# A change to a kernel

A Trainium2 kernel in Tile for eight cores. Each change is traced through the code before it is run; then its result is given, and at the end why.

## The reference

~~~python
import jax
import jax.numpy as jnp
from jax import lax
import numpy as np
D_MODEL = 1024
BATCH = 1
SEQ = 2048
DEPTH = 1
CHUNK = 64
N_META = 16
HEAD_DIM = 64
N_Q_HEADS = 16
N_KV_HEADS = 2
Q_PER_KV = N_Q_HEADS // N_KV_HEADS
ATTN_WIDTH = N_Q_HEADS * HEAD_DIM
KV_WIDTH = N_KV_HEADS * HEAD_DIM
WINDOW = 128
WINDOW_CHUNKS = WINDOW // CHUNK
ROT_DIM = HEAD_DIM // 4
ROPE_THETA = 500000.0
POOL_WINDOWS = (2, 4, 8, 16)
N_POOL_GROUPS = len(POOL_WINDOWS)
POOL_WIDTH = D_MODEL
POOL_GROUP_DIM = POOL_WIDTH // N_POOL_GROUPS
MIX_WIDTH = ATTN_WIDTH + POOL_WIDTH
SPLIT_SIZES = (ATTN_WIDTH, KV_WIDTH, KV_WIDTH, ATTN_WIDTH, POOL_WIDTH, POOL_WIDTH)
IN_WIDTH = sum(SPLIT_SIZES)
SPLIT_POINTS = tuple(int(s) for s in np.cumsum(SPLIT_SIZES)[:-1])
EPS = 1e-6
NEG_INF = -1e30
kernel_name = "hymba_swa_sink_pool_hybrid"
def rms_norm(x, gain):
    xf = x.astype(jnp.float32)
    y = xf * lax.rsqrt(jnp.mean(xf * xf, axis=-1, keepdims=True) + EPS)
    return (y * gain.astype(jnp.float32)).astype(x.dtype)
def partial_rotary(x, pos):
    half = ROT_DIM // 2
    inv_freq = ROPE_THETA ** (-jnp.arange(half, dtype=jnp.float32) * (2.0 / ROT_DIM))
    ang = pos.astype(jnp.float32)[:, None] * inv_freq[None, :]
    cos = jnp.cos(ang)[None, :, None, :]
    sin = jnp.sin(ang)[None, :, None, :]
    xr = x[..., :ROT_DIM].astype(jnp.float32)
    x1, x2 = xr[..., :half], xr[..., half:]
    rot = jnp.concatenate([x1 * cos - x2 * sin, x2 * cos + x1 * sin], axis=-1)
    return jnp.concatenate([rot.astype(x.dtype), x[..., ROT_DIM:]], axis=-1)
def sink_attention(q, k, v, valid, sinks):
    s = jnp.einsum("bnqhgd,bnkhd->bnhgqk", q, k, preferred_element_type=jnp.float32)
    s = s.astype(jnp.float32) * (HEAD_DIM ** -0.5)
    s = jnp.where(valid[None, :, None, None, None, :], s, NEG_INF)
    sink = sinks.astype(jnp.float32).reshape(N_KV_HEADS, Q_PER_KV)[None, None, :, :, None, None]
    m = jnp.maximum(jnp.max(s, axis=-1, keepdims=True), sink)
    p = jnp.exp(s - m)
    denom = jnp.sum(p, axis=-1, keepdims=True) + jnp.exp(sink - m)
    p = (p / denom).astype(v.dtype)
    return jnp.einsum("bnhgqk,bnkhd->bnqhgd", p, v)
def chunked_window_attention(q, k, v, sinks):
    b, L = q.shape[0], q.shape[1]
    n_chunks = (L - N_META) // CHUNK
    q = q.reshape(b, L, N_KV_HEADS, Q_PER_KV, HEAD_DIM)
    q_meta, q_real = q[:, :N_META], q[:, N_META:]
    k_meta, k_real = k[:, :N_META], k[:, N_META:]
    v_meta, v_real = v[:, :N_META], v[:, N_META:]
    o_meta = sink_attention(q_meta[:, None], k_meta[:, None], v_meta[:, None],
                            jnp.ones((1, N_META), dtype=bool), sinks)[:, 0]
    q_c = q_real.reshape(b, n_chunks, CHUNK, N_KV_HEADS, Q_PER_KV, HEAD_DIM)
    k_c = k_real.reshape(b, n_chunks, CHUNK, N_KV_HEADS, HEAD_DIM)
    v_c = v_real.reshape(b, n_chunks, CHUNK, N_KV_HEADS, HEAD_DIM)
    chunk_idx = jnp.arange(n_chunks)
    meta_shape = (b, n_chunks, N_META, N_KV_HEADS, HEAD_DIM)
    k_parts = [jnp.broadcast_to(k_meta[:, None], meta_shape)]
    v_parts = [jnp.broadcast_to(v_meta[:, None], meta_shape)]
    valid_parts = [jnp.ones((n_chunks, N_META), dtype=bool)]
    for shift in range(WINDOW_CHUNKS - 1, -1, -1):
        pad = ((0, 0), (shift, 0), (0, 0), (0, 0), (0, 0))
        k_parts.append(jnp.pad(k_c, pad)[:, :n_chunks])
        v_parts.append(jnp.pad(v_c, pad)[:, :n_chunks])
        valid_parts.append(jnp.broadcast_to((chunk_idx >= shift)[:, None], (n_chunks, CHUNK)))
    k_win = jnp.concatenate(k_parts, axis=2)
    v_win = jnp.concatenate(v_parts, axis=2)
    valid = jnp.concatenate(valid_parts, axis=1)
    o_real = sink_attention(q_c, k_win, v_win, valid, sinks)
    o_real = o_real.reshape(b, n_chunks * CHUNK, N_KV_HEADS, Q_PER_KV, HEAD_DIM)
    o = jnp.concatenate([o_meta, o_real], axis=1)
    return o.reshape(b, L, ATTN_WIDTH)
def multiscale_pool_mixer(u, w_pool, pool_scale):
    b, L = u.shape[0], u.shape[1]
    uf = u.astype(jnp.float32).reshape(b, L, N_POOL_GROUPS, POOL_GROUP_DIM)
    cs = jnp.pad(jnp.cumsum(uf, axis=1), ((0, 0), (1, 0), (0, 0), (0, 0)))
    t = jnp.arange(L)
    means = []
    for g, w in enumerate(POOL_WINDOWS):
        lo = jnp.maximum(t + 1 - w, 0)
        csg = cs[:, :, g]
        win_sum = csg[:, 1:] - csg[:, lo]
        count = (t + 1 - lo).astype(jnp.float32)[None, :, None]
        means.append(win_sum / count)
    pooled = jnp.stack(means, axis=2) - uf
    mixed = jnp.einsum("blgc,gcd->blgd", pooled, w_pool.astype(jnp.float32))
    return (mixed.reshape(b, L, POOL_WIDTH) * pool_scale.astype(jnp.float32)).astype(u.dtype)
def setup_float32(seed: int = 0) -> dict:
    key = jax.random.key(0)
    ks = jax.random.split(key, 9)
    f32 = jnp.float32
    x = jax.random.normal(ks[0], (BATCH, SEQ, D_MODEL), f32)
    meta_tokens = jax.random.normal(ks[1], (N_META, D_MODEL), f32)
    norm_gain = 1.0 + 0.02 * jax.random.normal(ks[2], (DEPTH, D_MODEL), f32)
    w_in = jax.random.normal(ks[3], (DEPTH, D_MODEL, IN_WIDTH), f32) * (D_MODEL ** -0.5)
    attn_sinks = jax.random.normal(ks[4], (DEPTH, N_Q_HEADS), f32)
    w_pool = jax.random.normal(ks[5], (DEPTH, N_POOL_GROUPS, POOL_GROUP_DIM, POOL_GROUP_DIM), f32) * (POOL_GROUP_DIM ** -0.5)
    pool_scale = 1.0 + 0.1 * jax.random.normal(ks[6], (DEPTH, POOL_WIDTH), f32)
    w_out = jax.random.normal(ks[7], (DEPTH, MIX_WIDTH, D_MODEL), f32) * (MIX_WIDTH ** -0.5)
    final_norm_gain = 1.0 + 0.02 * jax.random.normal(ks[8], (D_MODEL,), f32)
    return {"x": x, "meta_tokens": meta_tokens, "norm_gain": norm_gain, "w_in": w_in,
            "attn_sinks": attn_sinks, "w_pool": w_pool, "pool_scale": pool_scale,
            "w_out": w_out, "final_norm_gain": final_norm_gain}
def reference_float32(x, meta_tokens, norm_gain, w_in, attn_sinks, w_pool, pool_scale, w_out, final_norm_gain):
    b = x.shape[0]
    meta = jnp.broadcast_to(meta_tokens[None].astype(x.dtype), (b, N_META, D_MODEL))
    h = jnp.concatenate([meta, x], axis=1)
    L = h.shape[1]
    pos = jnp.arange(L, dtype=jnp.int32)
    for layer in range(DEPTH):
        z = rms_norm(h, norm_gain[layer])
        proj = jnp.einsum("bld,de->ble", z, w_in[layer])
        q, k, v, g_attn, u_pool, g_pool = jnp.split(proj, SPLIT_POINTS, axis=-1)
        q = partial_rotary(q.reshape(b, L, N_Q_HEADS, HEAD_DIM), pos)
        k = partial_rotary(k.reshape(b, L, N_KV_HEADS, HEAD_DIM), pos)
        v = v.reshape(b, L, N_KV_HEADS, HEAD_DIM)
        o_attn = chunked_window_attention(q, k, v, attn_sinks[layer])
        o_pool = multiscale_pool_mixer(u_pool, w_pool[layer], pool_scale[layer])
        gated = jnp.concatenate([jax.nn.silu(g_attn) * o_attn, jax.nn.silu(g_pool) * o_pool], axis=-1)
        h = h + jnp.einsum("ble,ed->bld", gated, w_out[layer])
    return rms_norm(h, final_norm_gain)[:, N_META:]
_drawn_inputs = setup_float32
def setup_float32(seed=0):
    import zlib
    import numpy as np
    out = dict(_drawn_inputs(seed))
    spreads = {}
    factors = {'meta_tokens': 2.77, 'norm_gain': 5.472, 'attn_sinks': 8.0, 'final_norm_gain': 2.996}
    for name, (base, spread) in spreads.items():
        noise = np.random.default_rng([zlib.crc32(name.encode()), seed]).standard_normal(out[name].shape)
        drawn = base * np.exp(spread * noise) if base else spread * noise
        out[name] = jnp.asarray(drawn.astype(out[name].dtype))
    for name, factor in factors.items():
        out[name] = (out[name] * factor).astype(out[name].dtype)
    return out
def setup_inputs():
    return {k: jnp.asarray(v).astype(jnp.bfloat16) for k, v in setup_float32(0).items()}
def reference(**inputs):
    out = reference_float32(**{k: v.astype(jnp.float32) for k, v in inputs.items()})
    return jax.tree.map(lambda v: v.astype(jnp.bfloat16), out)
~~~

## The kernel

This version passes the check below.

~~~python
import numpy as np
import ml_dtypes
from concourse import mybir, bass
from concourse.libnrt import PhysicalAddress
import concourse.libnrt as libnrt
BF = mybir.dt.bfloat16
F32 = mybir.dt.float32
ALU = mybir.AluOpType
ACTF = mybir.ActivationFunctionType
AX = mybir.AxisListType
E = mybir.EngineType
EPS = 1e-6
NC_ = 352
KH, KQ, KM = 0, 64, 320
ZH, ZQ, ZM, ZN = 0, 64, 320, 384
NS = 128
def input_shard_spec():
    return {}
def core_table():
    half = 8
    inv = 500000.0 ** (-np.arange(half, dtype=np.float64) * (2.0 / 16))
    tab = np.zeros((8, 128, 2 * NC_), np.float32)
    stab = np.zeros((8, 128, NS + 2), np.float32)
    for r in range(8):
        pos = np.zeros(NC_)
        pos[KQ:KM] = 16 + 256 * r + np.arange(256)
        pos[KH:KQ] = (16 + 256 * r - 64 + np.arange(64)) if r else np.arange(64) % 16
        pos[KM:KM + 16] = np.arange(16)
        ang = pos[None, :] * inv[:, None]
        C = np.ones((128, NC_))
        S = np.zeros((128, NC_))
        for kv in range(2):
            b = kv * 64
            C[b:b + 8] = np.cos(ang)
            C[b + 8:b + 16] = np.cos(ang)
            S[b:b + 8] = -np.sin(ang)
            S[b + 8:b + 16] = np.sin(ang)
        tab[r, :, 0:NC_] = C
        tab[r, :, NC_:2 * NC_] = S
        sel = np.zeros((128, NS))
        for j in range(64):
            sel[j if r else 64 + j % 16, j] = 1.0
        for j in range(16):
            for w in range(2):
                sel[64 + j, 64 + 32 * w + j] = 1.0
        stab[r, :, 0:NS] = sel
        stab[r, :, NS + 1] = 1.0
        if r == 0:
            stab[r, 0:64, NS] = -1e30
            stab[r, 0:64, NS + 1] = -3.0
    return tab.astype(ml_dtypes.bfloat16), stab.astype(ml_dtypes.bfloat16)
CW = {}
ROT = [i + 8 if i < 8 else (i - 8 if i < 16 else i) for i in range(32)]
def const_table():
    parts = []
    off = 0
    def add(name, arr):
        nonlocal off
        CW[name] = (off, arr.shape[1])
        off += arr.shape[1]
        parts.append(arr)
    p = np.arange(128)
    selm = np.zeros((128, 32))
    selm[:, 0:16] = 1.0
    add("selm", selm)
    mask8 = np.zeros((128, 8, 64))
    for pp in range(128):
        mask8[pp, pp % 8, :] = 1.0
    add("mask8", mask8.reshape(128, 512))
    for n in (32,):
        add(f"fold{n}", (p[:, None] % n == p[None, :n]).astype(np.float32))
    return np.concatenate(parts, axis=1).astype(ml_dtypes.bfloat16)
def target_of(arm, r0=0):
    return PhysicalAddress.from_phys(
        libnrt.logical_to_physical_core_id(arm.logical - arm.logical % 8 + r0, arm.node_id_4), node_id=arm.node_id_4
    )
def arrivals(arm):
    tot = 0
    for r in range(1, 8):
        a = target_of(arm, r)
        tot += bin(libnrt.get_dma_mask_from_physical(a.phys, arm.pa.phys)).count("1")
    return tot
def kernel(tc, ins, outs):
    nc = tc.nc
    out = outs[0]
    ctab = const_table()
    ptab, stab = core_table()
    cdram = nc.inline_tensor(ctab, name="const_tab")
    sdram = nc.inline_tensor(stab, name="sel_tab")
    pdram = nc.inline_tensor(ptab, name="core_tab")
    from contextlib import ExitStack
    with ExitStack() as st:
        sb = st.enter_context(tc.sbuf_pool(name="sb", bufs=1))
        wk = st.enter_context(tc.sbuf_pool(name="wk", bufs=2))
        psum = st.enter_context(tc.psum_pool(name="psum", bufs=4))
        psuml = st.enter_context(tc.psum_pool(name="psuml", bufs=4))
        def T(shape, dt, name, tag=None):
            return sb.tile(shape, dt, name=name, tag=tag) if tag else sb.tile(shape, dt, name=name)
        def PS(name, shape=(128, 512), dt=F32):
            return psum.tile(list(shape), dt, name=name, tag="ps")
        def PL(name, shape=(128, 512), dt=F32):
            return psuml.tile(list(shape), dt, name=name, tag="pl")
        st.enter_context(tc.manual_schedule(engines={E.PE, E.DVE, E.Activation, E.Pool}))
        x = ins["x"]
        win, wout, wpool = ins["w_in"], ins["w_out"], ins["w_pool"]
        pid = nc.sync.partition_id()
        xt = [T([128, 1024], BF, "xt0"), T([128, 1024], BF, "xt1"), T([128, 1024], BF, "xt2")]
        NCA = 0
        cst = T([128, ctab.shape[1]], BF, "cst")
        ident = T([128, 128], BF, "ident")
        ones = T([128, 128], BF, "ones")
        nc.vector.memset(ones[:], 1.0)
        pt = T([128, ptab.shape[2]], BF, "pt")
        st_ = T([128, stab.shape[2]], BF, "st_")
        def C(name):
            o, n = CW[name]
            return cst[:, o:o + n]
        def wcols(t, o, name, c0, n, eng=None, k0=0, k1=8):
            (eng or nc.sync).dma_start(out=t[:, k0:k1, o:o + n], in_=win[0, 128 * k0:128 * k1, c0:c0 + n].rearrange("(k p) n -> p k n", p=128))
        def wslab(name, c0, n):
            t = T([128, 8, n], BF, name, tag=name + "_")
            wcols(t, 0, name, c0, n)
            return t
        wq = [T([128, 8, 512], BF, f"wq{i}", tag=f"wq{i}_") for i in range(2)]
        wcols(wq[0], 0, "wq0", 0, 256, nc.scalar, 0, 5)
        nc.sync.dma_start(out=xt[0][:], in_=x[0, bass.ds(pid * 256, 128), :])
        gna = T([8, 128], BF, "gna")
        gps = T([8, 128], BF, "gps")
        nc.scalar.dma_start(out=gps[:], in_=ins["pool_scale"][0, :].rearrange("(k p) -> k p", p=128))
        nc.gpsimd.dma_start(out=gna[:], in_=ins["norm_gain"][0, :].rearrange("(k p) -> k p", p=128))
        nc.gpsimd.affine_select(out=ident[:], in_=ones[:], pattern=[[-1, 128]], compare_op=ALU.is_equal, fill=0.0, base=0, channel_multiplier=1)
        ident = ident[:]
        nc.sync.dma_start(out=xt[1][:], in_=x[0, bass.ds(pid * 256 + 128, 128), :])
        wcols(wq[0], 0, "wq0", 0, 256, None, 5, 8)
        nc.sync.dma_start(out=st_[:], in_=sdram[bass.ds(pid, 1), :, :].rearrange("o p f -> (o p) f"))
        nc.sync.dma_start(out=xt[2][0:64, :], in_=x[0, bass.ds((pid * 256 + 1984) % 2048, 64), :])
        nc.sync.dma_start(out=xt[2][64:80, :], in_=ins["meta_tokens"][:, :])
        wkv = wslab("wkv", 1024, 256)
        wcols(wq[0], 256, "wq0", 256, 256)
        nc.sync.dma_start(out=pt[:], in_=pdram[bass.ds(pid, 1), :, :].rearrange("o p f -> (o p) f"))
        wcols(wq[1], 0, "wq1", 512, 512)
        sk = T([128, 16], BF, "sk")
        nc.sync.dma_start(out=sk[:], in_=ins["attn_sinks"][0, :].partition_broadcast(128))
        wu = [wslab("wu0", 2304, 512), wslab("wu1", 2816, 512)]
        nc.sync.dma_start(out=cst[:, NCA:], in_=cdram[:, NCA:])
        wg = [wslab("wg0", 1280, 512), wslab("wg1", 1792, 512)]
        wgp = [wslab("wgp0", 3328, 512), wslab("wgp1", 3840, 512)]
        wp = T([128, 4, 2, 256], BF, "wp")
        nc.sync.dma_start(out=wp[:], in_=wpool[0].rearrange("g (k p) d -> p g k d", p=128))
        woa = T([128, 8, 1024], BF, "woa")
        wor = wout[0]
        nc.sync.dma_start(out=woa[:], in_=wor[0:1024, :].rearrange("(k p) n -> p k n", p=128))
        wop = [T([128, 4, 1024], BF, "wop0"), T([128, 4, 1024], BF, "wop1")]
        for hh in range(2):
            nc.sync.dma_start(out=wop[hh][:], in_=wor[1024 + 512 * hh:1536 + 512 * hh, :].rearrange("(k p) n -> p k n", p=128))
        PIECES = [(32 * i, 32) for i in range(8)]
        fgs = {32: T([128, 256], BF, "fgs32")}
        for g in range(4):
            nc.sync.dma_start(out=fgs[32][32 * g:32 * g + 32, :], in_=ins["final_norm_gain"][256 * g:256 * g + 256].partition_broadcast(32))
        xs = []
        for i, (r0, n) in enumerate(PIECES):
            xs.append(T([128, 256], BF, f"xs{i}"))
            nc.sync.dma_start(out=xs[i][:], in_=x[0, bass.ds(pid * 256 + r0, n), :].rearrange("n (g w) -> g n w", w=256))
        wz = T([128, 512], BF, "wz")
        nc.vector.memset(wz[:], 0.0)
        pwarm = PS("pwarm")
        def warm(n):
            for _ in range(n):
                nc.tensor.matmul(pwarm[:], wz[:, 0:128], wz[:], start=True, stop=True)
        warm(7)
        epst = T([128, 1], F32, "epst")
        nc.vector.memset(epst[:], EPS)
        mhalf = T([128, 1], F32, "mhalf")
        nc.vector.memset(mhalf[:], -0.5)
        zT = T([128, 8, ZN], BF, "zT", tag="zg")
        zN = T([128, 8, 272], BF, "zN")
        ss = T([128, 4], F32, "ss")
        sb2 = T([128, 4], F32, "sb2")
        rs = T([128, 4], F32, "rs")
        rsv = T([128, 4], F32, "rsv")
        nc.gpsimd.memset(rsv[:], 0.0)
        junk = T([128, 1024], BF, "junk")
        junkv = T([128, 512], BF, "junkv")
        gains = T([128, 16], F32, "gains")
        selw = st_[0:80, 0:NS]
        def stats_a(t):
            n = 80 if t == 2 else 128
            w = 1024 if t == 2 else 512
            nc.scalar.activation(junk[0:n, 0:w], xt[t][0:n, 0:w], ACTF.Square, scale=1.0 / 32, accum_out=ss[0:n, t:t + 1])
        def stats_v(t):
            n = 128
            nc.vector.scalar_tensor_tensor(junkv[0:n, 0:512], xt[t][0:n, 512:1024], 1.0 / 1024, xt[t][0:n, 512:1024], ALU.mult, ALU.mult, accum_out=sb2[0:n, t:t + 1])
        def rms(t):
            n = 80 if t == 2 else 128
            if t == 2:
                nc.vector.tensor_scalar(ss[0:n, t:t + 1], ss[0:n, t:t + 1], EPS, None, ALU.add)
            else:
                nc.vector.scalar_tensor_tensor(ss[0:n, t:t + 1], ss[0:n, t:t + 1], EPS, sb2[0:n, t:t + 1], ALU.add, ALU.add)
            nc.gpsimd.tensor_tensor(rs[0:n, t:t + 1], ss[0:n, t:t + 1], mhalf[0:n, :], ALU.pow)
        dhl = {}
        def diag(t):
            n = 80 if t == 2 else 128
            base = selw if t == 2 else ident
            dh = T([128, 128], BF, f"dh{t}")
            dl = T([128, 128], BF, f"dl{t}")
            nc.vector.tensor_scalar(dh[0:n, :], base, rs[0:n, t:t + 1], None, ALU.mult)
            nc.vector.scalar_tensor_tensor(dl[0:n, :], base, rs[0:n, t:t + 1], dh[0:n, :], ALU.mult, ALU.subtract)
            dhl[t] = (dh, dl)
        def flip(t):
            pf = PL if t else PS
            banks = [pf("pza", (128, 5, 128), BF) if t < 2 else pf("pza", (128, 4, 128)), pf("pzb", (128, 4, 128), BF if t < 2 else F32)]
            ka = 5 if t < 2 else 4
            for k in range(8):
                o = banks[0][:, k, :] if k < ka else banks[1][:, k - ka, :]
                xk = xt[t][0:80 if t == 2 else 128, k * 128:k * 128 + 128]
                if t == 2:
                    nc.tensor.matmul(o, xk, selw, start=True, stop=True)
                else:
                    nc.tensor.transpose(o, xk, ident)
            return banks, ka
        def dest(t, k0, k1):
            if t == 2:
                return zT[:, k0:k1, :].rearrange("p k (b c) -> p k b c", c=64)[:, :, 0:6:5, :]
            return zT[:, k0:k1, ZQ + t * 128:ZQ + t * 128 + 128]
        def evac(t, f):
            banks, ka = f
            for k0, k1 in ((0, ka),) if t == 2 else ((0, 2), (2, ka)):
                ga = gains[:, k0:k1].unsqueeze(2)
                src = banks[0][:, k0:k1, :]
                if t == 2:
                    ga = ga.unsqueeze(3).to_broadcast([128, ka, 2, 64])
                    src = src.rearrange("p k (b c) -> p k b c", c=64)
                else:
                    ga = ga.to_broadcast([128, k1 - k0, 128])
                nc.vector.tensor_tensor(dest(t, k0, k1), src, ga, ALU.mult)
            for k in range(ka, 8):
                src = banks[1][:, k - ka, :]
                if t == 2:
                    src = src.rearrange("p (b c) -> p b c", c=64)
                nc.scalar.mul(dest(t, k, k + 1).squeeze(1), src, gains[:, k:k + 1])
        nc.scalar.preload_act_table_set("natural_log_exp_and_others")
        stats_a(0)
        g16 = PL("g16", (128, 16), BF)
        nc.tensor.transpose(g16[:, 0:8], gna[:], ident[0:8, 0:8])
        nc.tensor.transpose(g16[:, 8:16], gps[:], ident[0:8, 0:8])
        nc.vector.tensor_copy(gains[:], g16[:])
        for g in range(4):
            nc.gpsimd.tensor_scalar(gains[:, 8 + 2 * g:10 + 2 * g], gains[:, 8 + 2 * g:10 + 2 * g], 0.5 / (2 << g), None, ALU.mult)
        stats_v(0)
        f0 = flip(0)
        evac(0, f0)
        rms(0)
        f1 = flip(1)
        evac(1, f1)
        diag(0)
        stats_a(1)
        stats_v(1)
        rms(1)
        qT = T([128, 8, 256], BF, "qT")
        qst = {}
        def proj_q(ip, mid=None, at=0):
            pq = (PL if ip == 1 else PS)("pq", (128, 2, 256))
            for s in range(2):
                m = 2 * ip + s
                for k in range(8):
                    if mid and 8 * s + k == at:
                        mid()
                    nc.tensor.matmul(pq[:, s, :], wq[m // 4][:, k, (m % 4) * 128:(m % 4) * 128 + 128], zT[:, k, ZQ:ZM], start=k == 0, stop=k == 7)
            qst[ip] = pq
        pq = PS("pq", (128, 2, 256))
        for c0 in (0, 128):
            for m in range(2):
                for k in range(8):
                    nc.tensor.matmul(pq[:, m, c0:c0 + 128], wq[0][:, k, m * 128:m * 128 + 128], zT[:, k, ZQ + c0:ZQ + c0 + 128], start=k == 0, stop=k == 7)
        qst[0] = pq
        f2 = flip(2)
        stats_a(2)
        rms(2)
        diag(1)
        evac(2, f2)
        diag(2)
        Ct, St = pt[:, 0:NC_], pt[:, NC_:2 * NC_]
        V = T([128, 5, 128], BF, "V")
        VC = T([128, 128], BF, "VC")
        pv = PS("pv", (128, 3, 128))
        def v_window(w):
            for k in range(8):
                nc.tensor.matmul(pv[:, w, :], zT[:, k, 128 * w:128 * w + 128], wkv[:, k, 128:256], start=k == 0, stop=k == 7)
        pk = PS("pk", (128, NC_))
        def k_cols(c0, n):
            for k in range(8):
                nc.tensor.matmul(pk[:, c0:c0 + n], wkv[:, k, 0:128], zT[:, k, c0:c0 + n], start=k == 0, stop=k == 7)
        v_window(1)
        k_cols(KQ, 256)
        R = T([128, ZN], F32, "R")
        def r_rows():
            pR = PL("pR", (128, 256))
            for t in (0, 1):
                for i, d in enumerate(dhl[t]):
                    nc.tensor.matmul(pR[:, 128 * t:128 * t + 128], ones, d[:], start=i == 0, stop=i == 1)
            nc.scalar.copy(R[:, ZQ:ZM], pR[:])
        r_rows()
        def halo():
            for c0, n in ((KH, 64), (KM, 32)):
                k_cols(c0, n)
            v_window(0)
            pR2 = PL("pR2", (128, 128))
            for i, d in enumerate(dhl[2]):
                nc.tensor.matmul(pR2[:], ones[0:80, :], d[0:80, :], start=i == 0, stop=i == 1)
            nc.scalar.copy(R[:].rearrange("p (b c) -> p b c", c=64)[:, 0:6:5, :], pR2[:].rearrange("p (b c) -> p b c", c=64))
            v_window(2)
        proj_q(1, halo, 8)
        kraw = T([128, NC_], BF, "kraw")
        nc.gpsimd.tensor_copy(rsv[0:64, 0:1], rs[0:64, 2:3])
        nc.gpsimd.tensor_copy(rsv[64:128, 0:1], rs[0:64, 0:1])
        nc.gpsimd.tensor_copy(rsv[0:64, 1:2], rs[64:128, 0:1])
        nc.gpsimd.tensor_copy(rsv[64:128, 1:2], rs[0:64, 1:2])
        nc.gpsimd.tensor_copy(rsv[0:64, 2:3], rs[64:128, 1:2])
        nc.gpsimd.tensor_copy(rsv[64:80, 2:3], rs[64:80, 2:3])
        nc.gpsimd.tensor_copy(rsv[96:112, 2:3], rs[64:80, 2:3])
        for w, dst in ((0, V[:, 0, :]), (1, V[:, 2, :]), (2, VC[:])):
            nc.scalar.mul(dst, pv[:, w, :], rsv[:, w:w + 1])
        def z_norm(kk):
            nc.gpsimd.tensor_tensor(zN[:, kk:kk + 2, 16:272], zT[:, kk:kk + 2, ZQ:ZM], R[:, ZQ:ZM].unsqueeze(1).to_broadcast([128, 2, 256]), ALU.mult)
        def z_halo():
            nc.gpsimd.tensor_tensor(zN[:, :, 0:16], zT[:, :, ZQ - 16:ZQ], R[:, ZQ - 16:ZQ].unsqueeze(1).to_broadcast([128, 8, 16]), ALU.mult)
        kt1 = T([128, NC_], BF, "kt1")
        def swap(dst, src):
            nc.vector.stream_shuffle(dst.bitcast(F32), src.bitcast(F32), ROT)
        def v_shift():
            nc.scalar.copy(V[0:64, 1, :], V[64:128, 0, :])
            nc.scalar.copy(V[64:128, 1, :], V[0:64, 2, :])
            nc.scalar.copy(V[0:64, 3, :], V[64:128, 2, :])
            nc.scalar.copy(V[64:128, 3, :], VC[0:64, :])
            nc.scalar.copy(V[64:128, 4, :], VC[64:128, :])
            nc.scalar.copy(V[0:64, 4, :], VC[64:128, :])
        kd = T([128, 2, NC_], BF, "kd")
        ksw = T([128, NC_], BF, "ksw")
        kt2 = T([128, NC_], BF, "kt2")
        def add_k():
            for kv in range(2):
                b = 64 * kv
                nc.vector.tensor_tensor(kd[b:b + 64, kv, :], kt1[b:b + 64, :], kt2[b:b + 64, :], ALU.add)
            nc.scalar.copy(kd[64:128, 0, :], kd[0:64, 0, :])
            nc.scalar.copy(kd[0:64, 1, :], kd[64:128, 1, :])
        Cq = Ct[:, KQ:KM].unsqueeze(1).to_broadcast([128, 2, 256])
        Sq = St[:, KQ:KM].unsqueeze(1).to_broadcast([128, 2, 256])
        def raw_q(ip):
            pq = qst[ip]
            qraw = wk.tile([128, 2, 256], BF, name="qraw")
            nc.vector.tensor_tensor(qraw[:], pq[:], R[:, ZQ:ZM].unsqueeze(1).to_broadcast([128, 2, 256]), ALU.mult)
            qst[ip] = qraw
        def cos_q(ip):
            qraw = qst[ip]
            q1 = wk.tile([128, 2, 544], BF, name="q1", tag="f0")[:, :, 0:256]
            (nc.vector if ip < 2 else nc.gpsimd).tensor_tensor(q1, qraw[:], Cq, ALU.mult)
            qst[ip] = (qraw, q1)
        q2s = {}
        def sw_q(ip):
            qraw = qst[ip][0]
            qsw = wk.tile([128, 2, 256], BF, name="qsw")
            swap(qsw[:].rearrange("p a b -> p (a b)"), qraw[:].rearrange("p a b -> p (a b)"))
            q2s[ip] = qsw
        def rot_mul(ip):
            q2 = wk.tile([128, 2, 544], BF, name="q2", tag="f1")[:, :, 0:256]
            nc.vector.tensor_tensor(q2, q2s[ip][:], Sq, ALU.mult)
            q2s[ip] = q2
        def rot_add(ip):
            nc.vector.tensor_tensor(qT[:, 2 * ip:2 * ip + 2, :], qst[ip][1], q2s[ip], ALU.add)
        z_norm(0)
        z_norm(2)
        z_norm(4)
        z_norm(6)
        z_halo()
        raw_q(0)
        cos_q(0)
        sw_q(0)
        rot_mul(0)
        nc.vector.tensor_tensor(kraw[:], pk[:], R[:, 0:NC_], ALU.mult)
        rot_add(0)
        swap(ksw[:], kraw[:])
        nc.vector.tensor_tensor(kt1[:], kraw[:], Ct, ALU.mult)
        nc.vector.tensor_tensor(kt2[:], ksw[:], St, ALU.mult)
        add_k()
        raw_q(1)
        cos_q(1)
        sw_q(1)
        rot_mul(1)
        rot_add(1)
        v_shift()
        proj_q(2)
        raw_q(2)
        nM = T([128, 4, 32], BF, "nM")
        nc.gpsimd.memset(nM[:], 0.0)
        skn = T([128, 2, 2, 2, 4], F32, "skn")
        for hp in range(2):
            for cp in range(2):
                nc.gpsimd.tensor_scalar(skn[:, :, hp, cp, :], sk[:, hp::2].rearrange("p (a b) -> p a b", a=2), -1.0, None, ALU.mult)
        biasm = T([128, 1], F32, "biasm")
        nc.gpsimd.tensor_copy(biasm[:], st_[:, NS:NS + 1])
        cm = T([128, 1], F32, "cm")
        nc.gpsimd.tensor_copy(cm[:], st_[:, NS + 1:NS + 2])
        pooled = T([128, 8, 256], BF, "pooled")
        us = {}
        u_tiles = st.enter_context(tc.sbuf_pool(name="up", bufs=4))
        def u_half(g, s):
            if s == 0:
                us[g] = u_tiles.tile([128, 2, 272], BF, name="u")
            u = us[g]
            m = 2 * g + s
            pu = (PL if g == 3 else PS)("pu", (128, 272))
            c0 = 16 - (2 << g)
            for k in range(8):
                nc.tensor.matmul(pu[:, c0:272], wu[m // 4][:, k, (m % 4) * 128:(m % 4) * 128 + 128], zN[:, k, c0:272], start=k == 0, stop=k == 7)
            if m in (0, 1, 2):
                nc.scalar.copy(u[:, s, c0:272], pu[:, c0:272])
            else:
                nc.vector.tensor_copy(u[:, s, c0:272], pu[:, c0:272])
        def u_pool(g):
            u = us[g]
            po = pooled[:, 2 * g:2 * g + 2, :]
            if g == 0:
                nc.gpsimd.tensor_tensor(po, u[:, :, 15:271], u[:, :, 16:272], ALU.subtract)
                return
            cur, lo = u, 16 - (2 << g)
            for lev in range(g + 1):
                sh = 1 << lev
                nxt = wk.tile([128, 2, 272], F32, name=f"w{lev}", tag=f"f{lev % 2}")
                lo2 = lo + sh
                nc.gpsimd.tensor_tensor(nxt[:, :, lo2:272], cur[:, :, lo2:272], cur[:, :, lo2 - sh:272 - sh], ALU.add)
                cur, lo = nxt, lo2
            def finish():
                nc.vector.scalar_tensor_tensor(po, u[:, :, 16:272], -float(2 << g), cur[:, :, 16:272], ALU.mult, ALU.add)
            return finish
        gate = T([128, 16, 256], BF, "gate")
        last_th = [None]
        th_pool = st.enter_context(tc.sbuf_pool(name="thp", bufs=4))
        def gate_pair(m0):
            pg = (PL if m0 == 0 else PS)("pg", (128, 2, 256))
            for s in range(2):
                m = m0 + s
                w = (wg if m < 8 else wgp)[(m % 8) // 4]
                for k in range(8):
                    nc.tensor.matmul(pg[:, s, :], w[:, k, (m % 4) * 128:(m % 4) * 128 + 128], zN[:, k, 16:272], start=k == 0, stop=k == 7)
            th = th_pool.tile([128, 2, 256], BF, name="th", tag="th")
            last_th[0] = th
            def gate_out():
                nc.scalar.activation(th[:], pg[:], ACTF.Tanh, scale=0.5)
                nc.vector.scalar_tensor_tensor(gate[:, m0:m0 + 2, :], th[:], 1.0, pg[:], ALU.add, ALU.mult)
            return gate_out
        mask8 = C("mask8").rearrange("p (a b) -> p a b", a=8)
        HS = [128, 2, 2, 2, 4]
        Mm, Mt, MS, nb, Lw, Lm, es = [T(HS, F32, n) for n in ("Mm", "Mt", "MS", "nb", "Lw", "Lm", "es")]
        dm = T([128, 2, 2, 8, 16], F32, "dm")
        je = T([128, 128], BF, "je")
        def meta_max(kv):
            psm = [PS("psm", (128, 2, 4, 16)) for _ in range(2)]
            for mm in range(4):
                for cp in range(2):
                    for par in range(2):
                        c = 2 * cp + par
                        for hp in range(2):
                            b = 64 * hp
                            nc.tensor.matmul(psm[hp][64 * par:64 * par + 64, cp, mm, :], qT[b:b + 64, 4 * kv + mm, 64 * c:64 * c + 64], kd[b:b + 64, kv, KM:KM + 16], start=True, stop=True)
            return psm
        def meta_red(kv, psm):
            for hp in range(2):
                src = psm[hp][:].rearrange("p a b c -> p (a b) c")
                if kv == 0:
                    nc.scalar.copy(dm[:, kv, hp], src)
                else:
                    nc.vector.tensor_copy(dm[:, kv, hp], src)
            for hp in range(2):
                nc.vector.tensor_reduce(Mt[:, kv, hp], dm[:, kv, hp], AX.X, ALU.max)
        def meta_cap(kv):
            nc.vector.scalar_tensor_tensor(MS[:, kv], Mt[:, kv], -0.125, skn[:, kv], ALU.mult, ALU.min)
        def row_scores(kv, cp):
            ps_ = [(PS if kv and cp else PL)("psr", (128, 4, 128)) for _ in range(2)]
            for mm in range(4):
                m = kv * 4 + mm
                for par in range(2):
                    c = 2 * cp + par
                    for hp in range(2):
                        b = 64 * hp
                        nc.tensor.matmul(ps_[hp][64 * par:64 * par + 64, mm, :], qT[b:b + 64, m, 64 * c:64 * c + 64], kd[b:b + 64, kv, KH + 64 * c:KH + 64 * c + 128], start=True, stop=True)
            def red(hps=(0, 1)):
                for hp in hps:
                    nc.vector.tensor_reduce(Mm[:, kv, hp, cp], ps_[hp][:], AX.X, ALU.max)
            def off():
                nc.vector.scalar_tensor_tensor(nb[:, kv, :, cp], Mm[:, kv, :, cp], -0.125, MS[:, kv, :, cp], ALU.mult, ALU.min)
            def exps(hps=(0, 1)):
                for hp in hps:
                    for mm in range(4):
                        nc.scalar.activation(je[:], ps_[hp][:, mm, :], ACTF.Exp, bias=nb[:, kv, hp, cp, mm:mm + 1], scale=0.125, accum_out=Lw[:, kv, hp, cp, mm:mm + 1])
            return red, off, exps
        def meta_d(kv):
            for hp in range(2):
                nc.vector.scalar_tensor_tensor(dm[:, kv, hp], dm[:, kv, hp], 0.125, nb[:, kv, hp].rearrange("p a b -> p (a b)").unsqueeze(2).to_broadcast([128, 8, 16]), ALU.mult, ALU.add)
        cos_q(2)
        sw_q(2)
        row = {}
        def rows(kv):
            psm = meta_max(kv)
            for cp in range(2):
                row[kv, cp] = row_scores(kv, cp)
            return psm
        proj_q(3, lambda: row.update(psm=rows(0)), 10)
        meta_red(0, row["psm"])
        red, off, exps0 = row[0, 0]
        red()
        meta_cap(0)
        off()
        rot_mul(2)
        u_half(0, 0)
        exps0((0,))
        raw_q(3)
        cos_q(3)
        rot_add(2)
        u_half(0, 1)
        exps0((1,))
        red, off, exps1 = row[0, 1]
        red()
        sw_q(3)
        off()
        rot_mul(3)
        u_half(1, 0)
        exps1()
        u_half(1, 1)
        rot_add(3)
        u_pool(0)
        u1 = u_pool(1)
        u_half(2, 0)
        meta_red(1, rows(1))
        red, off, exps0 = row[1, 0]
        red()
        meta_cap(1)
        off()
        exps0()
        u_half(2, 1)
        red, off, exps1 = row[1, 1]
        red((0,))
        u2 = u_pool(2)
        u_half(3, 0)
        red((1,))
        u_half(3, 1)
        off()
        exps1()
        meta_d(0)
        meta_d(1)
        nc.vector.tensor_tensor(es[:], nb[:], skn[:], ALU.subtract)
        u1()
        u3 = u_pool(3)
        nc.scalar.activation(dm[:], dm[:], ACTF.Exp)
        nc.scalar.activation(es[:], es[:], ACTF.Exp)
        early = [gate_pair(m) for m in (0, 2, 4, 6)]
        nc.vector.tensor_reduce(Lm[:].rearrange("p a b c d -> p (a b c d)"), dm[:].rearrange("p a b c d -> p (a b c) d"), AX.X, ALU.add)
        c0 = [t[:].rearrange("p a b c d -> p (a b) c d")[:, :, 0, :] for t in (Lw, Lm)]
        c1 = [t[:].rearrange("p a b c d -> p (a b) c d")[:, :, 1, :] for t in (Lw, Lm)]
        nc.vector.scalar_tensor_tensor(c0[0], c0[1], cm[:], c0[0], ALU.mult, ALU.add)
        nc.vector.tensor_tensor(c1[0], c1[1], c1[0], ALU.add)
        nc.vector.tensor_tensor(Lw[:], Lw[:], es[:], ALU.add)
        nc.scalar.activation(Lw[:], Lw[:], ACTF.Ln, scale=2.0)
        nc.vector.tensor_tensor(nb[:], nb[:], Lw[:], ALU.subtract)
        for kv in range(2):
            nbj = nb[:, kv].rearrange("p a b c -> p (a b) c")
            nc.vector.tensor_scalar(nM[:, :, 4 * kv:4 * kv + 4], nbj, 8.0, None, ALU.mult)
            nc.vector.scalar_tensor_tensor(nM[:, :, 8 + 4 * kv:12 + 4 * kv], nbj, 8.0, nM[:, :, 4 * kv:4 * kv + 4], ALU.mult, ALU.subtract)
        early[0]()
        early[1]()
        pnm = PL("pnm", (128, 128), BF)
        nc.tensor.transpose(pnm[:], nM[:].rearrange("p a b -> p (a b)"), ident)
        bd = [T([128, 8, 64], BF, f"bd{par}") for par in range(2)]
        for par in range(2):
            nc.vector.tensor_tensor(bd[par][:], pnm[:, par * 64:par * 64 + 64].unsqueeze(1).to_broadcast([128, 8, 64]), mask8, ALU.mult)
        early[2]()
        early[3]()
        PT = T([128, 4, 2, 8, 64], BF, "PT")
        PTm = T([128, 2, 8, 64], BF, "PTm")
        selm = C("selm")
        def key_scores(par):
            pst = {}
            for cp in range(2):
                for kv in range(2):
                    for hp in range(2):
                        c = 2 * cp + par
                        b = 64 * hp
                        if kv == 0:
                            pst[cp, hp] = PL("pst", (128, 8, 64))
                        nc.tensor.matmul(pst[cp, hp][:, 4 * kv:4 * kv + 4, :], kd[b:b + 64, kv, KH + 64 * c:KH + 64 * c + 128], qT[b:b + 64, 4 * kv:4 * kv + 4, 64 * c:64 * c + 64], start=kv == 0, stop=False, skip_group_check=True)
            for cp in range(2):
                for hp in range(2):
                    j = 2 * hp + cp
                    nc.tensor.matmul(pst[cp, hp][:], ones[32 * j:32 * j + 32, :], bd[par][32 * j:32 * j + 32, :, :], start=False, stop=True, skip_group_check=True)
            for cp in range(2):
                for hp in range(2):
                    c = 2 * cp + par
                    bias = biasm[:] if c == 0 else 0.0
                    nc.scalar.activation(PT[:, c, hp, :, :], pst[cp, hp][:], ACTF.Exp, bias=bias, scale=0.125)
        def meta_scores():
            pstm = [PS("pstm", (128, 8, 64)) for _ in range(2)]
            for c in range(4):
                for hp in range(2):
                    j = 2 * hp + c // 2
                    nc.tensor.matmul(pstm[hp][32 * c:32 * c + 32, :, :], selm[32 * j:32 * j + 32, :], bd[c % 2][32 * j:32 * j + 32, :, :], start=True, stop=False, skip_group_check=True)
            for kv in range(2):
                for c in range(4):
                    for hp in range(2):
                        b = 64 * hp
                        nc.tensor.matmul(pstm[hp][32 * c:32 * c + 32, 4 * kv:4 * kv + 4, :], kd[b:b + 64, kv, KM:KM + 32], qT[b:b + 64, 4 * kv:4 * kv + 4, 64 * c:64 * c + 64], start=False, stop=kv == 1, skip_group_check=True)
            for hp in range(2):
                nc.scalar.activation(PTm[:, hp, :, :], pstm[hp][:], ACTF.Exp, scale=0.125)
        gate_pair(8)()
        key_scores(0)
        u2()
        gate_pair(10)()
        key_scores(1)
        meta_scores()
        u3()
        gate_pair(12)()
        gated = T([128, 16, 256], BF, "gated", tag="zg")
        def values(cs):
            po = {c: PL("po", (128, 8, 64)) for c in cs}
            for c in cs:
                for kv in range(2):
                    for hp in range(2):
                        nc.tensor.matmul(po[c][64 * hp:64 * hp + 64, 4 * kv:4 * kv + 4, :], V[:, c, 64 * kv:64 * kv + 64], PT[:, c, hp, 4 * kv:4 * kv + 4, :], start=kv == 0, stop=False, skip_group_check=True)
            for kv in range(2):
                for hp in range(2):
                    for c in cs:
                        nc.tensor.matmul(po[c][64 * hp:64 * hp + 64, 4 * kv:4 * kv + 4, :], V[32 * c:32 * c + 32, 4, 64 * kv:64 * kv + 64], PTm[32 * c:32 * c + 32, hp, 4 * kv:4 * kv + 4, :], start=False, stop=kv == 1, skip_group_check=True)
            def out_of(c):
                nc.vector.tensor_tensor(gated[:, 0:8, 64 * c:64 * c + 64], po[c][:], gate[:, 0:8, 64 * c:64 * c + 64], ALU.mult)
            return out_of
        def pool_mix(g):
            pm = PS("pm", (128, 2, 256))
            for dh in range(2):
                for k in range(2):
                    nc.tensor.matmul(pm[:, dh, :], wp[:, g, k, dh * 128:dh * 128 + 128], pooled[:, 2 * g + k, :], start=k == 0, stop=k == 1)
            for dh in range(2):
                m = 2 * g + dh
                if g < 2:
                    ms = wk.tile([128, 2, 272], F32, name="ms", tag=f"f{dh}")[:, 0, 0:256]
                    nc.scalar.mul(ms, pm[:, dh, :], gains[:, 8 + m:9 + m])
                    nc.gpsimd.tensor_tensor(gated[:, 8 + m, :], ms, gate[:, 8 + m, :], ALU.mult)
                    continue
                nc.vector.scalar_tensor_tensor(gated[:, 8 + m, :], pm[:, dh, :], gains[:, 8 + m:9 + m], gate[:, 8 + m, :], ALU.mult, ALU.mult)
        pool_mix(0)
        pool_mix(1)
        gate_pair(14)()
        pool_mix(2)
        pool_mix(3)
        vo = values((0, 1, 2, 3))
        for c in range(4):
            vo(c)
        sqd = T([128, 1], F32, "sqd")
        nc.scalar.activation(sqd[:], last_th[0][:, 0, 0:1], ACTF.Sqrt, bias=epst[:], scale=0.0)
        def wo(k):
            return woa[:, k, :] if k < 8 else wop[(k - 8) // 4][:, (k - 8) % 4, :]
        fold = {}
        for n in (32,):
            fold[n] = T([128, n], F32, f"fold{n}")
            nc.vector.tensor_copy(fold[n][:], C(f"fold{n}"))
        lnd = []
        for tag in ("wq0_", "wq1_", "wu0_", "wu1_"):
            lp = T([128, 2, 8, 256], BF, "landp_" + tag, tag=tag)
            lnd += [lp[:, 0], lp[:, 1]]
        def post_a(i, pp):
            r0, n = PIECES[i]
            w = 8 * n
            hi = wk.tile([128, w], F32, name=f"hi{n}")
            si = wk.tile([128, 1], F32, name="si")
            if i == len(PIECES) - 1:
                hi = pp
            else:
                nc.vector.tensor_tensor(hi[:], pp[:], xs[i][:], ALU.add)
            nc.scalar.activation(junkv[:, 0:w], hi[:], ACTF.Square, scale=1.0 / 32, accum_out=si[:])
            if i == len(PIECES) - 1:
                nc.vector.tensor_tensor(hf[:], pp[:], fgs[n][:], ALU.mult)
            return hi, si
        def post_b(i, hi, si):
            n = PIECES[i][1]
            psi = PS("psi", (128, 1))
            for g in range(128 // n):
                nc.tensor.matmul(psi[n * g:n * g + n, :], fold[n][:, 0:n], si[:], start=True, stop=True)
            rj = wk.tile([128, 1], F32, name="rj")
            ri = wk.tile([128, 1], F32, name="ri")
            nc.scalar.activation(ri[:], psi[:], ACTF.Sqrt, bias=epst[:])
            nc.vector.reciprocal(rj[:], ri[:])
            if i == len(PIECES) - 1:
                nc.vector.tensor_scalar(lnd[i][:, 0, :], hf[:], rj[:], None, ALU.mult)
            else:
                nc.vector.scalar_tensor_tensor(lnd[i][:, 0, :], hi[:], rj[:], fgs[n][:], ALU.mult, ALU.mult)
        hf = T([128, 256], F32, "hf")
        prev = None
        for i, (r0, n) in enumerate(PIECES):
            w = 8 * n
            pp = PS("pp", (128, w))
            last = i == len(PIECES) - 1
            if last:
                for g in range(128 // n):
                    nc.tensor.matmul(pp[n * g:n * g + n, :], ident[:, r0 - 128:r0 - 128 + n], xt[1][:, g * w:g * w + w], start=True, stop=False, skip_group_check=True)
            order = [(j + 8) % 16 for j in range(16)] if i == 0 else range(16)
            for j, k in enumerate(order):
                if prev and j == 9:
                    post_b(*prev)
                for g in range(128 // n):
                    nc.tensor.matmul(pp[n * g:n * g + n, :], gated[:, k, r0:r0 + n], wo(k)[:, g * w:g * w + w], start=j == 0 and not last, stop=j == 15, skip_group_check=True)
            prev = (i,) + post_a(i, pp)
        post_b(*prev)
        r0, n = PIECES[-1]
        w = 8 * n
        out8 = out[0].rearrange("(s r) c -> r s c", s=8)
        nc.scalar.dma_start(out=out8[r0:r0 + n, 0, :].rearrange("n (g w) -> g n w", w=w), in_=lnd[-1][:, 0, :])
        allnd = [l[:, 1:8, :] for l in lnd]
        with tc.collective(replica_groups=[list(range(8))], shared_outs=allnd, sems=len(PIECES)) as cc:
            for i, (r0, n) in enumerate(PIECES):
                w = 8 * n
                for arm in tc.SwitchCoreId([E.Pool, E.SP], n=128):
                    r = arm.logical % 8
                    if r == 0:
                        if i == 0:
                            cc.wait_entry_barrier(synchronizes=allnd)
                        cc.wait_inc(cc.sems[i], arrivals(arm), acquire=[allnd[i]])
                        end = i == len(PIECES) - 1
                        for g in range(128 // n):
                            if end:
                                (nc.gpsimd if g == 1 else nc.sync).dma_start(out=out8[r0:r0 + n, 1:8, w * g:w * g + w], in_=lnd[i][n * g:n * g + n, 1:8, :])
                            else:
                                (nc.sync if g < 2 else nc.gpsimd).dma_start(out=out8[r0:r0 + n, :, w * g:w * g + w], in_=lnd[i][n * g:n * g + n, :, :])
                    else:
                        tgt = target_of(arm)
                        cc.remote_dma(
                            lnd[i][:, r, :], lnd[i][:, 0, :], remote_sem=cc.sems[i], pid=tgt.pnc, routing_id=tgt.rid,
                            dma_engine_mask=libnrt.get_dma_mask_from_physical(arm.pa.phys, tgt.phys),
                        )
~~~

## The check

Each version is built for the chip and then run in the instruction-level simulator with its race detector on. The run must end, and the outputs must be finite and agree with the reference within bounds. A version can fail by a data race, a semaphore race, a deadlock, NaN or inf, wrong values, a read of memory that it has not written, or a refusal by the build. The simulator fills memory that was never written with NaN and refuses most reads of bytes that still belong to an earlier tile. Tile gives a tile its slot at its first write; tiles of one tag take their slots in the order in which the code first writes them, while other ready work may be reordered; a deadlock over slots is found when the kernel is built.

## Change 1, to the kernel above

~~~diff
--- before.py
+++ after.py
@@ -269,9 +269,9 @@
             qst[ip] = pq
         pq = PS("pq", (128, 2, 256))
         for c0 in (0, 128):
-            for m in range(2):
-                for k in range(8):
-                    nc.tensor.matmul(pq[:, m, c0:c0 + 128], wq[0][:, k, m * 128:m * 128 + 128], zT[:, k, ZQ + c0:ZQ + c0 + 128], start=k == 0, stop=k == 7)
+            for k in (0, 1, 5, 2, 3, 4, 6, 7):
+                for m in range(2):
+                    nc.tensor.matmul(pq[:, m, c0:c0 + 128], wq[0][:, k, m * 128:m * 128 + 128], zT[:, k, ZQ + c0:ZQ + c0 + 128], start=c0 + k + m == 0, stop=k == 7, skip_group_check=True)
         qst[0] = pq
         f2 = flip(2)
         stats_a(2)
~~~

### Trace

1. The diff has one hunk, the hand-written first q projection. For each `c0` in (0, 128) it swaps the `m` and `k` loops and walks k as `(0, 1, 5, 2, 3, 4, 6, 7)`. It replaces `start=k == 0` with `start=c0 + k + m == 0`, keeps `stop=k == 7`, and adds `skip_group_check=True`. It touches the PSUM tile `pq` (tag `ps`) and reads `wq[0]` and `zT`. No semaphore, pool, tag or shape changes.

2. Bank arithmetic. `PS("pq", (128, 2, 256))` in F32 is 512 × 4 = 2048 bytes per partition, one full bank. The four output blocks are m=0,c0=0: columns 0..127; m=0,c0=128: 128..255; m=1,c0=0: 256..383; m=1,c0=128: 384..511. They are disjoint and all lie in that bank.

3. When does `start` fire? `+` binds before `==`, so the test is (c0+k+m) == 0. Trip 1 is c0=0, k=0, m=0: true. Trip 2 is k=0, m=1: sum 1, false. At c0=128 the sum is at least 128, always false. That gives exactly one start in 32 matmuls, and it is the first issued.

4. With the groups now interleaved in one bank, is any partial sum wiped or any stale value added? The Trainium skill's PSUM page says a `first_mm` matmul clears the written bits of the whole 2 KiB bank in the quadrants it writes, and that a matmul without the flag overwrites where the bit is clear and adds where it is set. The stationary slice `m * 128:m * 128 + 128` gives M=128, so all four quadrants are cleared on trip 1, whatever `pwarm` or an earlier tile left there.

5. Running the bits by hand: trip 1 overwrites columns 0..127 and sets them. Trip 2 finds 256..383 clear and overwrites. Trips 3 and 4 (k=1) find both set and add. Trip 5 (k=5, m=0) adds, as does every trip up to 16 (k=7, m=1). Trip 17 (c0=128, k=0, m=0) writes 128..255, still clear: it overwrites. Trip 18 does the same at 384..511. Trips 19 to 32 add. Each block receives eight k terms once. Setting bits per quadrant and column does no harm, because the blocks share no columns.

6. Would interleaving with the former flags have been the hazard? A second `start` at k=0, m=1 would clear block 0's bits before its k=1 term. The new condition gives False there, so that failure is absent.

7. Is `stop` well placed? k=7 is last in the tuple, so each block ends on its stop. Matmuls without start into the bank after a stop occur at trip 17. `skip_group_check=True` covers the bracket check, and the skill gives `last_mm` no observable effect, so the bits persist.

8. Operands at k=5. `zT[:, 5, 64:192]` is written by `nc.scalar.mul(dest(t, k, k + 1)...)` in `evac(0, f0)`, with `banks[1]` index 0. `wq[0][:, 5:8, 0:256]` comes from the `wcols(wq[0], 0, "wq0", 0, 256, None, 5, 8)` DMA. Both are traced before these matmuls, so Tile orders the reads. At c0=128 the columns 192..319 come from `evac(1, f1)`, also earlier.

9. Can the fixed PE order now cycle? The k=5 matmul waits for ScalarE, whose earlier work is DMA issue, the table preload, `stats_a(0)` and the muls, needing `flip(0)` and `gains`. The k=2 matmul waits for VectorE's second `evac(0)` multiply. `flip(0)`, `flip(1)` and the `g16` transposes all precede on PE. None of these needs `pq`, hence no cycle.

10. Slots and the reader. First writes under tag `ps` stay `pwarm`, `pza`, `pzb`, `pq`: four slots, unchanged. `raw_q(0)` reads `pq[:]` whole through `qst[0]`, after all 32 matmuls in traced order, and all 512 columns are written. VectorE touches the bank only then, so no bank conflict appears.

11. Leftover Python names: `k` ends at 7 and `m` at 1, as before, and later uses rebind them.

12. Weighing: the riskiest access is the c0=128, k=0 write without a start. It is closed by the single first `start` clearing the full bank and by the disjoint columns. Only the fp32 summation order changes. The forecast is that the version passes.

Verdict before the run: it passes the check (chance of passing: 96 in 100).

### Result

The version passed the check.

## Why change 1 passed

A near version gave wrong values:

~~~text
AssertionError: relative error 2.333487e-01 > 2e-2
assert 0.23334869077637757 < 0.02
~~~

From that version to this one:

~~~diff
--- before.py
+++ after.py
@@ -272,5 +272,5 @@
             for k in (0, 1, 5, 2, 3, 4, 6, 7):
                 for m in range(2):
-                    nc.tensor.matmul(pq[:, m, c0:c0 + 128], wq[0][:, k, m * 128:m * 128 + 128], zT[:, k, ZQ + c0:ZQ + c0 + 128], start=k == 0, stop=k == 7, skip_group_check=True)
+                    nc.tensor.matmul(pq[:, m, c0:c0 + 128], wq[0][:, k, m * 128:m * 128 + 128], zT[:, k, ZQ + c0:ZQ + c0 + 128], start=c0 + k + m == 0, stop=k == 7, skip_group_check=True)
         qst[0] = pq
         f2 = flip(2)
~~~

The place where this could most easily break is the shared bank. `pq` is 2 × 256 fp32 per partition, 2048 bytes: all four blocks sit in one 2 KiB bank, and the new loops keep the m=0 and m=1 sums open together.

The Trainium skill's PSUM page gives the deciding rule: a matmul with the start flag clears the written bits of the whole bank in the quadrants it writes, and one without it overwrites where the bit is clear and adds where it is set.

`start=c0 + k + m == 0` is true once in 32 matmuls, on the first issued. Each other block's first matmul finds clear bits and overwrites; the later seven add. Columns are disjoint, so no block sets another's bits.

The near version kept `start=k == 0`. At k=0, m=1 it clears block m=0's bits, so that block's k=1 matmul overwrites the k=0 term. The same happens at c0=128: both m=0 blocks lose one of eight terms. That fits its message, a finite result with relative error 0.233 against 0.02. The two versions differ only in that flag.

The passing kernel before the change also used `start=k == 0`, but its k loop was innermost: each block had finished before the next start cleared its bits, and clearing leaves the data.

The trace in hindsight. The forecast was right. Steps 3 to 5 decided it: one start in 32, then clear bits and disjoint columns for the other three blocks. Step 6 named the fault that the near version's flag makes and that accounts for its message. One detail is off: step 7 puts the matmuls without a start after a stop at trip 17, but the first is trip 16, which follows the stop of trip 15; the conclusion does not change. Step 7's claim that `skip_group_check=True` covers the bracket check rested on a guess; the result settles that trips 16 and 17, which write without a start after block m=0's stop at trip 15, are accepted. The pass also settles, for this run, step 9's doubt about a cycle through the `evac` writes on ScalarE and VectorE. The chip itself was not run.

To carry over. When a loop swap leaves several accumulation groups open in one PSUM bank and the same quadrants, count the start flags in issue order: only the first matmul there may carry one, and the groups must use disjoint columns.
